# Earlier, split prefetch of the first two gated-attention tiles from the attention phase into the finishing phase

A Trainium2 kernel in raw Bass, reviewed for correctness before it was run.

## The reference

~~~python
import jax, jax.numpy as jnp
from jax import lax
import numpy as np
D_MODEL = 1024
BATCH = 1
SEQ = 2048
DEPTH = 2
DEC_BATCH = 8
DEC_SEQ = 16
PAST_LEN = 256
CHUNK = 64
N_A_LAYERS = DEPTH // 2
N_B_LAYERS = DEPTH - N_A_LAYERS
CONV_WIDTH = 3
D_CONV = D_MODEL
N_HEADS = 16
HEAD_DIM = 64
D_ATTN = N_HEADS * HEAD_DIM
Q_BLOCK = 128
EPS = 1e-6
kernel_name = "yoco_shortconv_stickbreaking_step"
def _rmsnorm(x, g):
    xf = x.astype(jnp.float32)
    y = xf * lax.rsqrt(jnp.mean(xf * xf, axis=-1, keepdims=True) + EPS)
    return (y * g.astype(jnp.float32)).astype(x.dtype)
def _short_conv_mixer(xn, prev, w_in, conv_w, w_out):
    proj = xn @ w_in
    b_gate, c_gate, h, z = jnp.split(proj, 4, axis=-1)
    u = c_gate * h
    T = u.shape[1]
    up = jnp.concatenate([prev.astype(u.dtype), u], axis=1)
    conv = conv_w[0] * up[:, 0:T]
    for i in range(1, CONV_WIDTH):
        conv = conv + conv_w[i] * up[:, i:i + T]
    y = jax.nn.silu(z) * b_gate * conv
    return y @ w_out, up[:, T:]
def _sb_block(q, qpos, k, v, kpos):
    scale = HEAD_DIM ** -0.5
    z = jnp.einsum('bqhd,bkhd->bhqk', q, k, preferred_element_type=jnp.float32) * scale
    causal = kpos[None, :] < qpos[:, None]
    log_keep = jnp.where(causal, jax.nn.log_sigmoid(-z), 0.0)
    rev = lax.cumsum(log_keep, axis=log_keep.ndim - 1, reverse=True)
    after = jnp.concatenate([rev[..., 1:], jnp.zeros_like(rev[..., :1])], axis=-1)
    log_a = jnp.where(causal, jax.nn.log_sigmoid(z) + after, -jnp.inf)
    a = jnp.exp(log_a)
    o = jnp.einsum('bhqk,bkhd->bqhd', a, v.astype(jnp.float32))
    return o.astype(q.dtype)
def _sb_prompt(q, k, v):
    b, T, H, d = q.shape
    nb = T // Q_BLOCK
    pos = jnp.arange(T, dtype=jnp.int32)
    qb = q.reshape(b, nb, Q_BLOCK, H, d)
    qpos = pos.reshape(nb, Q_BLOCK)
    def per_seq(args):
        qs, ks, vs = args
        def per_block(a):
            qblk, qp = a
            return _sb_block(qblk[None], qp, ks[None], vs[None], pos)[0]
        return lax.map(per_block, (qs, qpos))
    out = lax.map(per_seq, (qb, k, v))
    return out.reshape(b, T, H, d)
def _sb_sample(q, k_new, v_new, past_k, past_v):
    past = past_k.shape[1]
    tn = q.shape[1]
    k_all = jnp.concatenate([past_k.astype(k_new.dtype), k_new], axis=1)
    v_all = jnp.concatenate([past_v.astype(v_new.dtype), v_new], axis=1)
    kpos = jnp.arange(past + tn, dtype=jnp.int32)
    qpos = past + jnp.arange(tn, dtype=jnp.int32)
    return _sb_block(q, qpos, k_all, v_all, kpos)
def _trunk(x, conv_prev, past_k, past_v,
           a_norm_pre, a_w_in, a_conv_w, a_w_out, a_norm_post,
           kv_norm, w_k, w_v,
           b_norm_pre, b_w_in, b_w_out, b_norm_post):
    b, T, _ = x.shape
    new_conv = []
    k = v = None
    for layer in range(DEPTH):
        if layer < N_A_LAYERS:
            i = layer
            h, st = _short_conv_mixer(_rmsnorm(x, a_norm_pre[i]), conv_prev[i],
                                      a_w_in[i], a_conv_w[i], a_w_out[i])
            new_conv.append(st)
            x = x + _rmsnorm(h, a_norm_post[i])
        else:
            j = layer - N_A_LAYERS
            if j == 0:
                kv_in = _rmsnorm(x, kv_norm)
                k = (kv_in @ w_k).reshape(b, T, N_HEADS, HEAD_DIM)
                v = (kv_in @ w_v).reshape(b, T, N_HEADS, HEAD_DIM)
            proj = _rmsnorm(x, b_norm_pre[j]) @ b_w_in[j]
            q, z = jnp.split(proj, 2, axis=-1)
            q = q.reshape(b, T, N_HEADS, HEAD_DIM)
            if past_k is None:
                o = _sb_prompt(q, k, v)
            else:
                o = _sb_sample(q, k, v, past_k, past_v)
            h = (jax.nn.silu(z) * o.reshape(b, T, D_ATTN)) @ b_w_out[j]
            x = x + _rmsnorm(h, b_norm_post[j])
    return x, jnp.stack(new_conv, axis=0), k, v
def setup_inputs(seed: int = 0) -> dict:
    key = jax.random.key(seed)
    ks = jax.random.split(key, 20)
    f32 = jnp.float32
    nrm = lambda k, shape, s: jax.random.normal(k, shape, f32) * s
    return {
        "x_prompt": nrm(ks[0], (BATCH, SEQ, D_MODEL), 1.0),
        "x_sample": nrm(ks[1], (DEC_BATCH, DEC_SEQ, D_MODEL), 1.0),
        "state_conv": nrm(ks[2], (N_A_LAYERS, DEC_BATCH, CONV_WIDTH - 1, D_CONV), 1.0),
        "cache_k": nrm(ks[3], (DEC_BATCH, PAST_LEN, N_HEADS, HEAD_DIM), 1.0),
        "cache_v": nrm(ks[4], (DEC_BATCH, PAST_LEN, N_HEADS, HEAD_DIM), 1.0),
        "a_norm_pre": 1.0 + nrm(ks[5], (N_A_LAYERS, D_MODEL), 0.02),
        "a_w_in": nrm(ks[6], (N_A_LAYERS, D_MODEL, 4 * D_CONV), D_MODEL ** -0.5),
        "a_conv_w": nrm(ks[7], (N_A_LAYERS, CONV_WIDTH, D_CONV), CONV_WIDTH ** -0.5),
        "a_w_out": nrm(ks[8], (N_A_LAYERS, D_CONV, D_MODEL), D_CONV ** -0.5),
        "a_norm_post": 1.0 + nrm(ks[9], (N_A_LAYERS, D_MODEL), 0.02),
        "kv_norm": 1.0 + nrm(ks[10], (D_MODEL,), 0.02),
        "w_k": nrm(ks[11], (D_MODEL, D_ATTN), D_MODEL ** -0.5),
        "w_v": nrm(ks[12], (D_MODEL, D_ATTN), D_MODEL ** -0.5),
        "b_norm_pre": 1.0 + nrm(ks[13], (N_B_LAYERS, D_MODEL), 0.02),
        "b_w_in": nrm(ks[14], (N_B_LAYERS, D_MODEL, 2 * D_ATTN), D_MODEL ** -0.5),
        "b_w_out": nrm(ks[15], (N_B_LAYERS, D_ATTN, D_MODEL), D_ATTN ** -0.5),
        "b_norm_post": 1.0 + nrm(ks[16], (N_B_LAYERS, D_MODEL), 0.02),
    }
def reference(x_prompt, x_sample, state_conv, cache_k, cache_v,
              a_norm_pre, a_w_in, a_conv_w, a_w_out, a_norm_post,
              kv_norm, w_k, w_v,
              b_norm_pre, b_w_in, b_w_out, b_norm_post):
    weights = (a_norm_pre, a_w_in, a_conv_w, a_w_out, a_norm_post,
               kv_norm, w_k, w_v, b_norm_pre, b_w_in, b_w_out, b_norm_post)
    conv0 = jnp.zeros((N_A_LAYERS, x_prompt.shape[0], CONV_WIDTH - 1, D_CONV), x_prompt.dtype)
    y_prompt, conv_state_prompt, k_prompt, v_prompt = _trunk(x_prompt, conv0, None, None, *weights)
    y_sample, conv_state_sample, k_sample, v_sample = _trunk(x_sample, state_conv, cache_k, cache_v, *weights)
    return (y_prompt, y_sample, conv_state_prompt, conv_state_sample, k_prompt, v_prompt, k_sample, v_sample)
_drawn_inputs = setup_inputs
def setup_inputs(seed=0):
    import zlib
    import numpy as np
    out = dict(_drawn_inputs(seed))
    spreads = {}
    factors = {'a_norm_post': 3.278, 'kv_norm': 2.886, 'b_norm_pre': 4.149, 'b_norm_post': 4.945}
    for name, (base, spread) in spreads.items():
        noise = np.random.default_rng([zlib.crc32(name.encode()), seed]).standard_normal(out[name].shape)
        drawn = base * np.exp(spread * noise) if base else spread * noise
        out[name] = __import__('jax').numpy.asarray(drawn.astype(out[name].dtype))
    for name, factor in factors.items():
        out[name] = (out[name] * factor).astype(out[name].dtype)
    return out
~~~

## The kernel before

This version passed the check below.

Parts that the change does not touch are left out, as marked.

~~~python
import concourse.bass as bass
from concourse import mybir
from contextlib import ExitStack
import itertools
import numpy as np
F32 = mybir.dt.float32
F32R = mybir.dt.float32r
ALU = mybir.AluOpType
ACT = mybir.ActivationFunctionType
P = 128
D = 1024
KT = D // P
SEQ = 2048
NB, NQ = 8, 16
T = SEQ + NB * NQ
NT = T // P
PAST = 256
H, HD = 16, 64
SCALE = HD ** -0.5
EPS = 1e-6
CW = 3
GROUPS = [(0, 512), (512, 512), (1024, 384), (1408, 384), (1792, 384)]
NG = len(GROUPS)
QT = SEQ // P
QG = 4
NGQ = QT // QG
MASKED = -1e30
# ... lines 28 to 48 left out
def is_sample(j, s, slots=2):
    return isinstance(j, int) and slots * j + s == NT - 1
def apart(eng, passed):
    eng.sem_inc(passed, 1)
def wait_past(eng, sem, count):
    if not (isinstance(count, int) and count <= 0):
        eng.wait_ge(sem, count)
def make_tools(nc, ctx):
    def sb(name, shape, dt=F32):
        return ctx.enter_context(nc.sbuf_tensor(name, shape, dt))
    def pb(name, shape):
        return ctx.enter_context(nc.psum_tensor(name, shape, F32))
    sems = []
    def sem(name):
        sems.append(nc.alloc_semaphore(name))
# ... lines 64 to 71 left out
def phase_norm_in(nc, x_prompt, x_sample, ident, epsb, xh, xl, consts, begin_next, room, pg):
    with ExitStack() as ctx:
        sb, pb, sem, sem2 = make_tools(nc, ctx)
        S = 4
# ... lines 76 to 87 left out
        HK = KT // 2
# ... lines 89 to 169 left out
def stream_room(nc, ctx, tag, n_gains):
    new = lambda name, shape, dt=F32: ctx.enter_context(nc.sbuf_tensor(tag + name, shape, dt))
# ... lines 172 to 202 left out
def weight_stream(pool, n_iter, order, room, raw_loaded, scaled, hi_ready, w_ready, mm_done, passed):
    raw, wh, wl, _ = room
    n = len(order)
    def turn(c, first, last):
        for m, (view, gain) in enumerate(order):
            s, u = m % 2, c * (n // 2) + m // 2
# ... lines 209 to 237 left out
def phase_conv(nc, order, room, pg, st_rows, cw_all, ident, xh, xl, y_t, y_stored, e_stored, conv_p, conv_s):
    with ExitStack() as ctx:
# ... lines 240 to 262 left out
        C, HH, Z, B = range(4)
# ... lines 264 to 365 left out
def out_weights(nc, ctx, tag):
    wh = ctx.enter_context(nc.sbuf_tensor(tag + "wh", [P, KT, D], F32R))
    at = (nc.sbuf_base + 31) // 32 * 32
    ctx.enter_context(nc.sbuf_tensor(tag + "w_room", [P, KT * D], F32))
    raw, wl = (nc.alloc_sbuf_tensor_at(tag + n, [P, KT, D], dt, offset=at) for n, dt in (("raw", F32), ("wl", F32R)))
    return raw, wh, wl
def load_weights(sp, w_out, raw, w_loaded, kts):
    for kt in kts:
        sp.dma_start(raw[:, kt, :], w_out[kt * P:(kt + 1) * P, :]).then_inc(w_loaded[kt], 16)
def phase_out(nc, tag, y_t, y_stored, e_stored, w_out, post_gain, x_prompt, x_sample, ident, epsb, out_prompt, out_sample,
              x32, begin_next):
    with ExitStack() as ctx:
# ... lines 378 to 402 left out
        def _(sp):
            def load_y(j, s):
                sp.dma_start(y_in[:, s, :, :], y_view[:, :, bass.ds((2 * j + s) * P, P)]).then_inc(y_loaded[s], 16)
            def load(j, s):
                if not (isinstance(j, int) and j == 0):
# ... lines 408 to 435 left out
        def _(act):
            def split(j, s):
                act.wait_ge(y_loaded[s], 16 * (j + 1))
                act.wait_ge(mm_done[s], j)
                act.activation(yh[s][:, :, :], y_in[:, s, :, :], ACT.Copy).then_inc(y_hi[s], 1)
            def rms(src, j, s, k):
                act.wait_ge(rstd_ready[s], 2 * j + k)
# ... lines 443 to 451 left out
            def keep(j, s):
                act.wait_ge(turned[s], j + 1)
                act.activation(x32[:, :, bass.ds((2 * j + s) * P, P)], pt[:, s, :, :],
                               ACT.Copy).then_inc(kept[s], 1)
            def high_weights(kts):
                for kt in kts:
                    act.wait_ge(w_loaded[kt], 16)
# ... lines 459 to 465 left out
        def _(dve):
# ... lines 467 to 474 left out
            def tail(j, s):
# ... lines 476 to 484 left out
                dve.tensor_scalar(xs[:, :], xn[:, s, :], rstd[:, s, 1:2], None, ALU.mult).then_inc(scaled, 1)
            def low_weights(kts):
                for kt in kts:
                    dve.wait_ge(w_hi, kt + 1)
# ... lines 489 to 525 left out
Q, Z = 0, 1
PGROUPS = [(0, 448), (448, 448), (896, 448), (1344, 416), (1760, 416)]
PW = 448
NGX = len(PGROUPS)
N_WIDE = len([n for _, n in PGROUPS if n == PW])
def phase_keys(nc, k_v, v_v, qz_v, room, ident, x32, xl, x_d, qh_t, ql_t, kh_t, kl_t, k_prompt, v_prompt, k_sample,
               v_sample, early):
    with ExitStack() as ctx:
# ... lines 534 to 553 left out
        K, V = 0, 1
        X_PARTS = [(0, 2 * i, 2 * i + 2) for i in range(KT // 2)] + [(g, 0, KT) for g in range(1, NG)]
# ... lines 556 to 736 left out
Z_W = 512
ORDER = list(reversed(range(NGQ)))
UNITS = [(g, kp) for g in ORDER for kp in reversed(range(g + 1))]
PIECES = [(u, q) for u in range(len(UNITS)) for q in range(QG)]
BLOCKS = [(u, j) for u in range(len(UNITS)) for j in range(QG)]
N_UNIT, N_PIECE, N_BLOCK = len(UNITS), len(PIECES), len(BLOCKS)
NPAIR = H // 2
LEAD = 3800
PE_AT, ACT_AT, DVE_AT, POOL_AT, SP_AT = 0, 0, 600, 900, 1000
ZS, TS, US, KS, PS, AS, LAG = 2, 3, 4, 4, 8, 4, 2
Q_PAIRS = NPAIR - 2
PARTS = 4
PART_KT = KT // PARTS
FIRST_Q = SEQ - QG * P
V_AT, Q_AT, KH_AT, KL_AT = 0, 4 * SEQ, 8 * SEQ, 12 * SEQ
TOP_SIZE, EARLY_SIZE = 16 * SEQ, 8 * SEQ + 4 * (SEQ - FIRST_Q)
X_AT = 12 * SEQ
X_SIZE = 2 * 2 * (KT // 2) * PW * 4
LATE_SIZE = X_AT + X_SIZE + 3 * PW * 4
# ... lines 756 to 768 left out
PIECE_AT = run_up(piece_width(n) for n in range(N_PIECE))
BLOCK_AT = run_up(QG * P - block_from(b) for b in range(N_BLOCK))
HEAD = BLOCK_AT[-1]
# ... lines 772 to 825 left out
def phase_attend(nc, x_d, qz_v, w_room, qh_t, ql_t, kh_t, kl_t, sz_t, v_prompt, ident, identr, maskr, oa_t, ob_t,
                 late, at_top, early, o_stored, ahead):
    with ExitStack() as ctx:
        sb, pb, sem, sem2 = make_tools(nc, ctx)
        HK = KT // 2
# ... lines 831 to 833 left out
        v2 = [at_top("a_v0", [P, QT, 2, HD], F32R, V_AT), sb("a_v1", [P, QT, 2, HD], F32R)]
        x = late("a_x", [P, PARTS, PART_KT, 2, PW], F32R, X_AT)
        raw, (wh0,), (wl0,), (_, gain) = w_room
        wh, wl = [wh0, sb("a_wh1", [P, KT, P], F32R)], [wl0, sb("a_wl1", [P, KT, P], F32R)]
        v_in = sb("a_v_in", [P, 2, QT, HD])
        a = sb("a_a", [P, US, QG, Z_W])
        keep = sb("a_keep", [P, KS, Z_W + 1])
# ... lines 841 to 844 left out
        qh_out, ql_out, gate = (late("a_" + n, [P, PW], dt, X_AT + X_SIZE + i * PW * 4)
                                for i, (n, dt) in enumerate((("qh_out", F32R), ("ql_out", F32R), ("gate", F32))))
        pz = pb("a_pz", [P, ZS, Z_W])
        pt = pb("a_pt", [P, TS, QG * P])
# ... lines 849 to 851 left out
        assert nc.sbuf_base <= early.top - (TOP_SIZE - EARLY_SIZE)
        passed, passed_sp, q_rest = sem("a_passed"), sem("a_passed_sp"), sem("a_q_rest")
        qk_loaded, v_loaded = sem2("a_qk_loaded"), sem2("a_v_loaded")
        v_hi, v_ready = sem2("a_v_hi"), sem2("a_v_ready")
        z_ready, z_used, scanned, weighted = (sem("a_" + n) for n in ("z_ready", "z_used", "scanned", "weighted"))
        t_ready, at_hi, at_split, av_done = (sem("a_" + n) for n in ("t_ready", "at_hi", "at_split", "av_done"))
        ones_set, unread_set, o_read = sem("a_ones_set"), sem("a_unread_set"), sem("a_o_read")
        x_loaded = sem2("a_x_loaded", PARTS)
        raw_loaded = sem2("a_raw_loaded")
        w_scaled, w_hi, w_ready = ([sem(f"a_w_{n}_{m}") for m in "qz"] for n in ("scaled", "hi", "ready"))
        pq_ready = [sem(f"a_pq_ready_{m}") for m in "qz"]
        x_used = sem2("a_x_used", PARTS - 1) + [pq_ready[Z]]
        q_high, q_low, q_stored = sem("a_q_high"), sem("a_q_low"), sem("a_q_stored")
        z_open, z_gated, z_stored = sem("a_z_open"), sem("a_z_gated"), sem("a_z_stored")
        block = ctx.enter_context(nc.Block())
        def piece(pr, hh, n):
# ... lines 868 to 887 left out
        def all_pairs(eng, behind, do):
            for what, hh, n in schedule(-1, behind):
                if what == "score ahead":
                    do("score", 0, hh, n)
            for pr in range(NPAIR):
                one_pair(pr, behind, do)
        def one_pair(pr, behind, do):
            for what, hh, n in schedule(pr, behind):
                if what == "score ahead":
                    do("score", pr + 1, hh, n)
                else:
                    do(what, pr, hh, n)
        @block.sync
        def _(sp):
            def load(pr, hh):
                rows = bass.ds((2 * pr + hh) * HD, HD)
                for dst, top, bottom in ((q2, qh_t, ql_t), (kh2, kh_t, kh_t), (kl2, kl_t, kl_t)):
                    for part, src in ((slice(0, HD), top), (slice(HD, P), bottom)):
                        sp.dma_start(dst[hh][part, :].bitcast(F32), src[rows, 0:SEQ]).then_inc(qk_loaded[hh], 16)
            def load_v(pr, hh):
                cols = bass.ds((2 * pr + hh) * HD, HD)
                sp.dma_start(v_in[:, hh, :, :], v_prompt[:, cols].rearrange("(b p) d -> p b d", p=P))\
                  .then_inc(v_loaded[hh], 16)
            def load_x(gx, part):
                n = PGROUPS[gx][1]
                sp.dma_start(x[:, part, :, :, 0:n].bitcast(F32),
                             x_d[gx, :, part * PART_KT:(part + 1) * PART_KT, :, 0:n])\
                  .then_inc(x_loaded[part], 16)
            def load_raw(pr):
                for m in gates(pr):
                    col = pr + 2 if m == Q else pr
                    sp.dma_start(raw[:, m, :, :], qz_v[:, :, m, col, :]).then_inc(raw_loaded[m], 16)
            def do(what, pr, hh, n):
                last = is_pair(pr, NPAIR - 1)
                if what == "out":
                    g = n
                    sp.wait_ge(o_read, (2 * pr + hh) * NGQ + ORDER.index(g) + 1)
                    apart(sp, passed_sp)
                    rows, at = bass.ds((2 * pr + hh) * HD, HD), slice(g * QG * P, (g + 1) * QG * P)
                    sp.dma_start(oa_t[rows, at], o_sb[0:HD, g % 2, :]).then_inc(o_stored[g % 2], 16)
                    sp.dma_start(ob_t[rows, at], o_sb[HD:P, g % 2, :]).then_inc(o_stored[g % 2], 16)
                    if g == ORDER[-1] and not last:
                        sp.wait_ge(v_ready[hh], pr + 1)
                        apart(sp, passed_sp)
                        load_v(pr + 1, hh)
                    elif g == ORDER[-1] and hh == 0:
                        ahead.load_weights(sp, range(2))
                elif what == "scored":
                    sp.wait_ge(z_ready, piece(pr, hh, N_PIECE))
                    apart(sp, passed_sp)
                    if not last:
                        if not is_pair(pr, 0):
                            sp.wait_ge(q_stored, 32 * NGX * pr)
                            apart(sp, passed_sp)
                        load(pr + 1, hh)
                    elif hh == 0:
                        ahead.load_weights(sp, range(2, KT))
                    else:
                        ahead.load_sample(sp)
                        sp.wait_ge(z_stored, 16 * NGX * NPAIR)
                        sp.wait_ge(o_stored[ORDER[0] % 2], 32 * ((2 * pr + hh) * (NGQ // 2) + 1))
                        for part in range(PARTS):
                            sp.wait_ge(x_used[part], NGX * NPAIR)
                        apart(sp, passed_sp)
                        for t in range(2):
                            ahead.load_tile(sp, t)
                elif what == "part done":
                    gx, part = hh, n
                    if gx == NGX - 1 and last:
                        return
                    sp.wait_ge(x_used[part], NGX * pr + gx + 1)
                    apart(sp, passed_sp)
                    load_x((gx + 1) % NGX, part)
                elif what == "gate":
                    m, gx = hh, n
                    b0, n_ = PGROUPS[gx]
                    if m == Q:
                        rows = bass.ds((pr + 2) * P, P)
                        sp.wait_ge(q_low, NGX * pr + gx + 1)
                        apart(sp, passed_sp)
                        for src, dst in ((qh_out, qh_t), (ql_out, ql_t)):
                            sp.dma_start(dst[rows, b0:b0 + n_], src[:, 0:n_].bitcast(F32)).then_inc(q_stored, 16)
                    else:
                        sp.wait_ge(z_gated, NGX * pr + gx + 1)
                        apart(sp, passed_sp)
                        sp.dma_start(sz_t[bass.ds(pr * P, P), b0:b0 + n_], gate[:, 0:n_]).then_inc(z_stored, 16)
                elif what == "fetch" and not last:
                    for m in gates(pr):
                        sp.wait_ge(w_ready[m], 2 * pr + 2)
                    apart(sp, passed_sp)
                    load_raw(pr + 1)
            load_x(0, 0)
            for s in range(2):
                sp.wait_ge(early.rows_stored[s], 32 * NG * KT)
            load_v(0, 0)
            for part in range(1, PARTS):
                load_x(0, part)
            early.load_rest(sp, q_rest)
            load(0, 1)
            load_v(0, 1)
            all_pairs(sp, SP_AT, do)
        @block.tensor
        def _(pe):
            pe.sem_inc(t_ready, N_BLOCK)
            pe.sem_inc(av_done, N_BLOCK)
            def score(pr, hh, n):
                u, q = PIECES[n]
                g, kp = UNITS[u]
                i, p0, w = QG * g + q, kp * Z_W, piece_width(n)
                if is_pair(pr, 0) and hh == 0:
                    if n == 0:
                        pe.wait_ge(early.first_loaded, 96)
                    elif g == ORDER[1] and is_diagonal(u) and q == 0:
                        pe.wait_ge(q_rest, 32)
                elif n == 0:
                    pe.wait_ge(qk_loaded[hh], 96 * (pr + hh))
                pe.wait_ge(z_used, piece(pr, hh, n - ZS) + 1 + ZS)
# ... lines 1005 to 1010 left out
            def multiply(pr, hh, b):
                u, j = BLOCKS[b]
                c0, kb = block_from(b), QG * UNITS[u][1] + j
                first, last = is_diagonal(u) and j == 0, ends_group(b)
                if first:
                    wait_past(pe, o_read, (2 * pr + hh) * NGQ + ORDER.index(UNITS[u][0]))
                pe.wait_ge(at_split, blk(pr, hh, b) + 1)
                o = po[:, c0:QG * P]
                pe.matmul(o, v2[hh][:, kb, :, :], ath[:, b % AS, c0:], start=first, stop=False,
                          skip_group_check=True)
                pe.matmul(o, v2[hh][:, kb, :, :], atl[:, b % AS, c0:], start=False, stop=last,
                          skip_group_check=True).then_inc(av_done, 1)
            def value(pr, hh, b):
# ... lines 1024 to 1038 left out
            def chunk(pr, gx, m, part):
                n = PGROUPS[gx][1]
                if part == 0:
                    if m == Z and Q in gates(pr):
                        pe.wait_ge(q_low, NGX * pr + gx + 1)
                    else:
                        wait_past(pe, z_gated, NGX * pr + gx)
                if m == gates(pr)[0]:
                    pe.wait_ge(x_loaded[part], 16 * (NGX * pr + gx + 1))
                if gx == 0 and part % (PARTS // 2) == 0:
                    pe.wait_ge(w_ready[m], 2 * pr + 1 + part // (PARTS // 2))
                for k in range(PART_KT):
                    kt = part * PART_KT + k
# ... lines 1052 to 1054 left out
                    mm = pe.matmul(pq[:, 0:n], wl[m][:, kt, :], x_h, start=False, stop=(kt == KT - 1))
                if part == PARTS - 1:
                    mm.then_inc(pq_ready[m], 1)
                elif m == Z:
                    mm.then_inc(x_used[part], 1)
            def do(what, pr, hh, n):
                if what == "score":
                    score(pr, hh, n)
                elif what == "value":
                    value(pr, hh, n)
                elif what == "chunk":
                    chunk(pr, *hh, n)
            all_pairs(pe, PE_AT, do)
            for b in range(N_BLOCK - LAG, N_BLOCK):
                multiply(NPAIR - 1, 1, b)
        @block.scalar
        def _(act):
# ... lines 1072 to 1090 left out
            def copy_out(pr, hh, b):
                if ends_group(b):
                    g = UNITS[BLOCKS[b][0]][0]
                    act.wait_ge(av_done, blk(pr, hh, b) + 1 + N_BLOCK)
                    wait_past(act, o_stored[g % 2], 32 * ((2 * pr + hh) * (NGQ // 2) + ORDER.index(g) // 2))
                    act.activation(o_sb[:, g % 2, :], po[:, :], ACT.Copy).then_inc(o_read, 1)
            def project_out(pr, m, gx):
                n = PGROUPS[gx][1]
                act.wait_ge(pq_ready[m], NGX * pr + gx + 1)
                if m == Q:
                    wait_past(act, q_stored, 32 * (NGX * pr + gx))
                    act.activation(qh_out[:, 0:n], pq[:, 0:n], ACT.Copy).then_inc(q_high, 1)
                else:
                    wait_past(act, z_stored, 16 * (NGX * pr + gx))
                    act.activation(gate[:, 0:n], pq[:, 0:n], ACT.Sigmoid).then_inc(z_open, 1)
            def do(what, pr, hh, n):
# ... lines 1107 to 1116 left out
        def _(dve):
# ... lines 1118 to 1136 left out
            def project_out(pr, m, gx):
                n = PGROUPS[gx][1]
                if m == Q:
                    dve.wait_ge(q_high, NGX * pr + gx + 1)
                    dve.tensor_tensor(ql_out[:, 0:n], pq[:, 0:n], qh_out[:, 0:n].bitcast(F32),
                                      ALU.subtract).then_inc(q_low, 1)
                else:
                    dve.wait_ge(z_open, NGX * pr + gx + 1)
                    dve.tensor_tensor(gate[:, 0:n], pq[:, 0:n], gate[:, 0:n], ALU.mult).then_inc(z_gated, 1)
            def do(what, pr, hh, n):
                if what == "score":
                    score(pr, hh, n)
                elif what == "value":
                    value(pr, hh, n)
                elif what == "gate":
                    project_out(pr, hh, n)
            dve.memset(unread[:, :], 0.0).then_inc(unread_set, 1)
# ... lines 1154 to 1158 left out
        def _(pool):
            pool.sem_inc(weighted, N_PIECE)
            def score(pr, hh, n):
                u, q = PIECES[n]
                w = piece_width(n) - int(is_diagonal(u))
                if is_pair(pr, 0) and hh == 0 and n == QG:
                    split_v(0, 0)
                part = a[:, unit_slot(hh, u), q, 0:w]
                pool.wait_ge(scanned, piece(pr, hh, n) + 1 + N_PIECE)
                pool.tensor_tensor(part, part, prod[:, n % PS, 1:w + 1], ALU.mult).then_inc(weighted, 1)
            def split_v(pr, hh):
                pool.wait_ge(v_loaded[hh], 16 * (pr + 1))
                apart(pool, passed)
                pool.tensor_copy(v2[hh][:, :, 0, :], v_in[:, hh, :, :]).then_inc(v_hi[hh], 1)
                pool.wait_ge(v_hi[hh], pr + 1)
                pool.tensor_tensor(v2[hh][:, :, 1, :], v_in[:, hh, :, :], v2[hh][:, :, 0, :].bitcast(F32),
                                   ALU.subtract).then_inc(v_ready[hh], 1)
            def value(pr, hh, b):
                if b == N_BLOCK // 2:
                    if hh == 0:
                        pool.wait_ge(av_done, blk(pr, 0, 0) + N_BLOCK)
                        split_v(pr, 1)
                    elif not is_pair(pr, NPAIR - 1):
                        pool.wait_ge(av_done, blk(pr, 1, 0) + N_BLOCK)
                        split_v(pr + 1, 0)
            def split_gate(pr, m, half):
                kts = slice(half * HK, (half + 1) * HK)
                gain_b = gain[:, kts].unsqueeze(2).broadcast_to([P, HK, P])
                w, w_h, w_l = raw[:, m, kts, :], wh[m][:, kts, :], wl[m][:, kts, :]
                if half == 0:
                    wait_past(pool, pq_ready[m], NGX * pr)
                    wait_past(pool, raw_loaded[m], 16 * pr)
                    apart(pool, passed)
                pool.tensor_tensor(w, w, gain_b, ALU.mult).then_inc(w_scaled[m], 1)
                pool.wait_ge(w_scaled[m], 2 * pr + half + 1)
                apart(pool, passed)
                pool.tensor_copy(w_h, w).then_inc(w_hi[m], 1)
                pool.wait_ge(w_hi[m], 2 * pr + half + 1)
                pool.tensor_tensor(w_l, w, w_h.bitcast(F32), ALU.subtract).then_inc(w_ready[m], 1)
            def do(what, pr, hh, n):
                if what == "score":
                    score(pr, hh, n)
                elif what == "value":
                    value(pr, hh, n)
                elif what == "weights":
                    split_gate(pr + n, *hh)
            for done in (w_scaled[Q], w_hi[Q], w_ready[Q]):
                pool.sem_inc(done, 2)
            all_pairs(pool, POOL_AT, do)
class Ahead:
    def __init__(self, sem, sem2, late, at_top, qh_t, ql_t, kh_t, kl_t, cache_k, oa_t, ob_t, sz_t, w_out, x1):
        self.raw, self.wl = (at_top("g_" + n, [P, KT, D], dt, 0) for n, dt in (("raw", F32), ("wl", F32R)))
        self.k_in = late("s_k_in", [P, PAST // P, D], F32, 0)
        self.new = [late("s_" + n, [P, KT, P], F32, (8 + 4 * i) * 1024)
                    for i, n in enumerate(("qh", "ql", "knh", "knl"))]
        self.y_in = late("g_y_in", [P, 2, 3, KT, P], F32, X_AT)
        self.x_io = late("g_x", [P, 2, D], F32, X_AT + 24 * 1024)
        self.w_loaded, self.k_loaded, self.new_loaded = sem2("g_w_loaded", KT), sem("s_k_loaded"), sem("s_new_loaded")
        self.y_loaded, self.x_loaded = sem2("g_y_loaded"), sem2("g_x_loaded")
        self.new_from, self.y_from = (qh_t, ql_t, kh_t, kl_t), (oa_t, ob_t, sz_t)
        self.cache_k, self.w_out, self.x1 = cache_k, w_out, x1
    def load_weights(self, sp, kts):
        for kt in kts:
            sp.dma_start(self.raw[:, kt, :], self.w_out[kt * P:(kt + 1) * P, :]).then_inc(self.w_loaded[kt], 16)
    def load_keys(self, sp, b):
        for kb in range(PAST // P):
            sp.dma_start(self.k_in[:, kb, :], self.cache_k[b, kb * P:(kb + 1) * P, :]).then_inc(self.k_loaded, 16)
    def load_sample(self, sp):
        self.load_keys(sp, 0)
        for dst, src in zip(self.new, self.new_from):
            sp.dma_start(dst[:, :, :], feature_major(src)[:, :, SEQ:T]).then_inc(self.new_loaded, 16)
    def load_y(self, sp, u, s):
        tok = bass.ds((QT - 1 - u) * P, P)
        for i, v in enumerate(self.y_from):
            sp.dma_start(self.y_in[:, s, i, :, :], feature_major(v)[:, :, tok]).then_inc(self.y_loaded[s], 16)
    def load_x(self, sp, u, s):
        sp.dma_start(self.x_io[:, s, :], self.x1[bass.ds((QT - 1 - u) * P, P), :]).then_inc(self.x_loaded[s], 16)
    def load_tile(self, sp, u):
        self.load_y(sp, u, u)
        self.load_x(sp, u, u)
def feature_major(ap):
    return ap.rearrange("(kt p) t -> p kt t", p=P)
def phase_finish(nc, ahead, at_weights, top, cache_v, v_sample, ident, epsb, identr, mask_r, o_stored, post_gain,
                 out_prompt, out_sample):
    with ExitStack() as ctx:
        sb, pb, sem, sem2 = make_tools(nc, ctx)
        NK, KB = PAST + NQ, PAST // P
        HP = KT // 2
        W = HP * P
        PAD = P + 2 * NQ
        NROUND = KB * KT // 4
        raw, wl, k_in, y_in, x_io = ahead.raw, ahead.wl, ahead.k_in, ahead.y_in, ahead.x_io
        qh, ql, knh, knl = ahead.new
        w_loaded, k_loaded, new_loaded = ahead.w_loaded, ahead.k_loaded, ahead.new_loaded
        y_loaded, x_loaded = ahead.y_loaded, ahead.x_loaded
        wh = sb("g_wh", [P, KT, D], F32R)
        gain = sb("g_gain", [P, D])
        yh, yl = ([at_weights(f"g_{n}{s}", [P, KT, P], F32R, (2 * i + s) * KT * P * 4) for s in range(2)]
                  for i, n in enumerate(("yh", "yl")))
        xn = sb("g_xn", [P, D])
        ss, std, rstd = (sb("g_" + n, [P, 2]) for n in ("ss", "std", "rstd"))
        pad_h, pad_l = (sb(f"s_{n}", [P, 2, HP * PAD], F32R) for n in ("pad_h", "pad_l"))
        v_in = sb("s_v_in", [P, KB, D])
        vn_in = sb("s_vn_in", [NQ, D])
        kth, ktl = (sb(f"s_{n}", [P, KT, NK], F32R) for n in ("kth", "ktl"))
        a = sb("s_a", [P, 2, NK])
        keep = sb("s_keep", [P, 2, NK])
        prod = sb("s_prod", [P, 2, NK + 1])
        at = [sb(f"s_at{f}", [P, KB + 1, P]) for f in range(2)]
# ... lines 1268 to 1272 left out
        w_hi, w_lo = sem("g_w_hi"), sem("g_w_lo")
        gain_loaded, passed, passed_sp = sem("g_gain_loaded"), sem("g_passed"), sem("g_passed_sp")
        y_sum, y_whole, y_hi, y_lo = sem2("g_y_sum"), sem2("g_y_whole"), sem2("g_y_hi"), sem2("g_y_lo")
        stored = sem2("g_stored")
# ... lines 1277 to 1285 left out
        block = ctx.enter_context(nc.Block())
        assert NB == KT and QT == 2 * NB
        def rounds(first, end):
            for r in range(first, end):
# ... lines 1290 to 1296 left out
        def is_step(j, *which):
            return isinstance(j, int) and j in which
        @block.sync
        def _(sp):
# ... lines 1301 to 1304 left out
            def step(j):
                if not is_step(j, NB - 1):
                    sp.wait_ge(y_lo[1], j + 1)
                    apart(sp, passed_sp)
                    ahead.load_y(sp, 2 * j + 3, 1)
                if not is_step(j, 0):
                    sp.wait_ge(stored[1], 16 * j)
                    apart(sp, passed_sp)
                    ahead.load_x(sp, 2 * j + 1, 1)
                if not is_step(j, NB - 1):
                    sp.wait_ge(av_done, 2 * j + 2)
                    apart(sp, passed_sp)
                    load_v(j + 1)
                sp.wait_ge(stored[0], 16 * j + 16)
                apart(sp, passed_sp)
                if not is_step(j, NB - 1):
                    ahead.load_x(sp, 2 * j + 2, 0)
                else:
                    sp.dma_start(x_io[:, 0, :], ahead.x1[SEQ:T, :]).then_inc(x_loaded[0], 16)
                if not is_step(j, NB - 2, NB - 1):
                    sp.wait_ge(k_turned, NROUND * j + 2 * NROUND)
                    apart(sp, passed_sp)
                    ahead.load_keys(sp, j + 2)
                if not is_step(j, NB - 1):
                    sp.wait_ge(y_lo[0], j + 2)
                    apart(sp, passed_sp)
                    if is_step(j, NB - 2):
                        sp.dma_start(y_in[:, 0, 2, :, :], feature_major(ahead.y_from[2])[:, :, SEQ:T])\
                          .then_inc(y_loaded[0], 16)
                    else:
                        ahead.load_y(sp, 2 * j + 4, 0)
            load_v(0)
            sp.dma_start(gain[:, :], post_gain.partition_broadcast(P)).then_inc(gain_loaded, 16)
            sp.wait_ge(k_turned, NROUND)
            ahead.load_keys(sp, 1)
            for s in range(2):
                sp.wait_ge(o_stored[s], 32 * H * NGQ // 2)
            sp.wait_ge(y_lo[0], 1)
            ahead.load_y(sp, 2, 0)
# ... lines 1344 to 1486 left out
        def _(act):
# ... lines 1488 to 1502 left out
            def out(b):
                for f in range(2):
                    act.wait_ge(o_turned, 2 * b + f + 1)
                    for top in range(2):
                        rows = slice(top * HD, (top + 1) * HD)
                        mine = pka[rows, f, 0, :].rearrange("p (i g q) -> p i g q", g=2, q=NQ)[:, :, top, :]
                        act.activation(o_t[rows, HP * f:HP * (f + 1), bass.ds(b * NQ, NQ)], mine,
                                       ACT.Copy).then_inc(o_read, 1)
            def high(j, s):
                act.wait_ge(y_whole[s], j + 1)
                if not is_step(j, 0):
                    act.wait_ge(mm_done, 2 * j + s - 1)
                act.activation(yh[s][:, :, :], y_in[:, s, 0, :, :], ACT.Copy).then_inc(y_hi[s], 1)
            def rms(j, s):
                u = 2 * j + s
# ... lines 1518 to 1545 left out
            high_weights(0, KT // 2)
            squash(0)
            high_weights(KT // 2, KT)
            steps(act, step)
            high(NB, 0)
            rms(NB - 1, 1)
            rms(NB, 0)
        @block.vector
        def _(dve):
            def low_keys(b, first, end):
                for r, slot, kb, i0 in rounds(first, end):
                    cols = slice(kb * P, (kb + 1) * P)
                    dve.wait_ge(k_hi, NROUND * b + r + 1)
                    dve.tensor_tensor(ktl[:, i0:i0 + 4, cols], pka[:, slot, :, :],
                                      kth[:, i0:i0 + 4, cols].bitcast(F32), ALU.subtract).then_inc(k_lo, 1)
            def scan(b):
                for f in range(2):
                    dve.wait_ge(z_used, 2 * b + f + 1)
                    dve.tensor_tensor_scan(prod[:, f, 0:NK][:, ::-1], keep[:, f, :][:, ::-1],
                                           keep[:, f, :][:, ::-1], 1.0, ALU.mult, ALU.bypass).then_inc(scanned, 1)
                    dve.wait_ge(scanned, 2 * b + f + 1)
                    dve.tensor_tensor(a[:, f, :], a[:, f, :], prod[:, f, 1:NK + 1], ALU.mult).then_inc(weighted, 1)
            def pick(b):
                for f in range(2):
                    dve.wait_ge(av_done, 2 * b + f + 1)
                    for i in range(HP):
                        rows = slice(2 * NQ * i, 2 * NQ * (i + 1))
                        dve.tensor_copy(own[rows, f, :], pzo[rows, f, i * P:(i + 1) * P]).then_inc(picked, 1)
            def whole(j, s):
                y = y_in[:, s, 0, :, :]
                dve.wait_ge(y_loaded[s], 48 * (j + 1))
                dve.tensor_tensor(y, y, y_in[:, s, 1, :, :], ALU.add).then_inc(y_sum[s], 1)
                dve.wait_ge(y_sum[s], j + 1)
                dve.tensor_tensor(y, y, y_in[:, s, 2, :, :], ALU.mult).then_inc(y_whole[s], 1)
            def whole_sample():
                dve.wait_ge(y_loaded[0], 48 * NB + 16)
                dve.wait_ge(o_read, 4 * NB)
                dve.tensor_tensor(y_in[:, 0, 0, :, :], o_t[:, :, :], y_in[:, 0, 2, :, :], ALU.mult)                   .then_inc(y_whole[0], 1)
            def low(j, s):
                dve.wait_ge(y_hi[s], j + 1)
                dve.tensor_tensor(yl[s][:, :, :], y_in[:, s, 0, :, :], yh[s][:, :, :].bitcast(F32),
                                  ALU.subtract).then_inc(y_lo[s], 1)
            def tail(j, s):
                u = 2 * j + s
                dve.wait_ge(std_ready, u + 1)
                dve.reciprocal(rstd[:, s:s + 1], std[:, s:s + 1]).then_inc(rstd_ready, 1)
                dve.wait_ge(rstd_ready, u + 1)
                dve.scalar_tensor_tensor(xn[:, :], ph[:, s, :], rstd[:, s:s + 1], gain[:, :],
                                         ALU.mult, ALU.mult).then_inc(normed, 1)
                dve.wait_ge(normed, u + 1)
                dve.wait_ge(x_loaded[s], 16 * (j + 1))
                dve.tensor_tensor(x_io[:, s, :], xn[:, :], x_io[:, s, :], ALU.add).then_inc(summed, 1)
            def low_weights(first, end):
                for kt in range(first, end):
                    dve.wait_ge(w_hi, kt + 1)
                    dve.tensor_tensor(wl[:, kt, :], raw[:, kt, :],
                                      wh[:, kt, :].bitcast(F32), ALU.subtract).then_inc(w_lo, 1)
            def step(j):
                if not is_step(j, 0):
                    tail(j - 1, 1)
                    low(j, 1)
                if not is_step(j, NB - 1):
                    low_keys(j + 1, 0, 2)
                tail(j, 0)
                if not is_step(j, NB - 1):
                    low_keys(j + 1, 2, NROUND)
# ... lines 1612 to 1632 left out
def build(nc, x_prompt, x_sample, state_conv, cache_k, cache_v, a_norm_pre, a_w_in, a_conv_w, a_w_out,
# ... lines 1634 to 1639 left out
    def scratch(name, shape):
        return nc.dram_tensor(name, shape, F32, kind="Internal").ap()
    y_t, qh_t, ql_t, kh_t, kl_t, sz_t, oa_t, ob_t = (
        scratch(n, [D, T]) for n in ("y_t", "qh_t", "ql_t", "kh_t", "kl_t", "sz_t", "oa_t", "ob_t"))
    x1 = scratch("x1", [T, D])
    x_d = scratch("x_d", [NGX, P, KT, 2, PW])
    with ExitStack() as ctx:
        sb, pb, sem, sem2 = make_tools(nc, ctx)
# ... lines 1648 to 1674 left out
        with ExitStack() as act_ctx:
            slab_at = (nc.sbuf_base + 31) // 32 * 32
            act_ctx.enter_context(nc.sbuf_tensor("slab", [P, KT * T], F32))
            at_slab = lambda name, dt: nc.alloc_sbuf_tensor_at(name, [P, KT, T], dt, offset=slab_at)
            with ExitStack() as conv_ctx:
                new = lambda name, shape, dt=F32: conv_ctx.enter_context(nc.sbuf_tensor(name, shape, dt))
# ... lines 1681 to 1686 left out
                pg = [conv_ctx.enter_context(nc.psum_tensor(f"c_pg{g}", [P, 512], F32)) for g in range(NG)]
# ... lines 1688 to 1705 left out
        ctx.enter_context(nc.sbuf_tensor("late", [P, LATE_SIZE // 4], F32))
# ... lines 1707 to 1714 left out
_INS = ["x_prompt", "x_sample", "state_conv", "cache_k", "cache_v", "a_norm_pre", "a_w_in", "a_conv_w",
        "a_w_out", "a_norm_post", "kv_norm", "w_k", "w_v", "b_norm_pre", "b_w_in", "b_w_out", "b_norm_post"]
_OUTS = [(1, SEQ, D), (NB, NQ, D), (1, 1, 2, D), (1, NB, 2, D), (1, SEQ, H, HD), (1, SEQ, H, HD),
         (NB, NQ, H, HD), (NB, NQ, H, HD)]
def kernel(**inputs):
# ... lines 1720 to 1727 left out
    args = [nc.dram_tensor("in_" + n, a.shape, F32, kind="ExternalInput").ap() for n, a in arrays.items()]
    args += [nc.dram_tensor(f"out_{i}", s, F32, kind="ExternalOutput").ap() for i, s in enumerate(_OUTS)]
# ... lines 1730 to 1733 left out
~~~

## The change

The finishing phase needs the stored attention halves and the gate for its first two token tiles, and these used to be fetched only after the last scores of the last head pair. The change fetches the first seven feature blocks, the gate and the residual rows as soon as the last gate chunk has been stored and the `x` buffer is no longer read. The eighth block, which holds the last two heads, follows once the last head's first query group has been stored. `load_heads` carries the two parts, and the DVE waits on `y_loaded` are raised by the 32 that the two extra DMAs per tile add.

~~~diff
--- before.py
+++ after.py
@@ -931,8 +931,13 @@
                         apart(sp, passed_sp)
                         load_v(pr + 1, hh)
                     elif g == ORDER[-1] and hh == 0:
                         ahead.load_weights(sp, range(2))
+                    elif g == ORDER[0] and hh == 1:
+                        sp.wait_ge(o_stored[g % 2], 32 * ((2 * pr + hh) * (NGQ // 2) + 1))
+                        apart(sp, passed_sp)
+                        for t in range(2):
+                            ahead.load_heads(sp, t, slice(KT - 1, KT))
                 elif what == "scored":
                     sp.wait_ge(z_ready, piece(pr, hh, N_PIECE))
                     apart(sp, passed_sp)
                     if not last:
@@ -943,15 +948,8 @@
                     elif hh == 0:
                         ahead.load_weights(sp, range(2, KT))
                     else:
                         ahead.load_sample(sp)
-                        sp.wait_ge(z_stored, 16 * NGX * NPAIR)
-                        sp.wait_ge(o_stored[ORDER[0] % 2], 32 * ((2 * pr + hh) * (NGQ // 2) + 1))
-                        for part in range(PARTS):
-                            sp.wait_ge(x_used[part], NGX * NPAIR)
-                        apart(sp, passed_sp)
-                        for t in range(2):
-                            ahead.load_tile(sp, t)
                 elif what == "part done":
                     gx, part = hh, n
                     if gx == NGX - 1 and last:
                         return
@@ -970,8 +968,16 @@
                     else:
                         sp.wait_ge(z_gated, NGX * pr + gx + 1)
                         apart(sp, passed_sp)
                         sp.dma_start(sz_t[bass.ds(pr * P, P), b0:b0 + n_], gate[:, 0:n_]).then_inc(z_stored, 16)
+                        if last and gx == NGX - 1:
+                            sp.wait_ge(o_stored[ORDER[0] % 2], 32 * 2 * pr * (NGQ // 2))
+                            sp.wait_ge(z_stored, 16 * NGX * NPAIR)
+                            for part in range(PARTS):
+                                sp.wait_ge(x_used[part], NGX * NPAIR)
+                            apart(sp, passed_sp)
+                            for t in range(2):
+                                ahead.load_tile(sp, t)
                 elif what == "fetch" and not last:
                     for m in gates(pr):
                         sp.wait_ge(w_ready[m], 2 * pr + 2)
                     apart(sp, passed_sp)
@@ -1232,10 +1238,16 @@
         for i, v in enumerate(self.y_from):
             sp.dma_start(self.y_in[:, s, i, :, :], feature_major(v)[:, :, tok]).then_inc(self.y_loaded[s], 16)
     def load_x(self, sp, u, s):
         sp.dma_start(self.x_io[:, s, :], self.x1[bass.ds((QT - 1 - u) * P, P), :]).then_inc(self.x_loaded[s], 16)
+    def load_heads(self, sp, u, kts):
+        tok = slice((QT - 1 - u) * P, (QT - u) * P)
+        for i, v in enumerate(self.y_from[:2]):
+            sp.dma_start(self.y_in[:, u, i, kts, :], feature_major(v)[:, kts, tok]).then_inc(self.y_loaded[u], 16)
     def load_tile(self, sp, u):
-        self.load_y(sp, u, u)
+        tok = slice((QT - 1 - u) * P, (QT - u) * P)
+        self.load_heads(sp, u, slice(0, KT - 1))
+        sp.dma_start(self.y_in[:, u, 2, :, :], feature_major(self.y_from[2])[:, :, tok]).then_inc(self.y_loaded[u], 16)
         self.load_x(sp, u, u)
 def feature_major(ap):
     return ap.rearrange("(kt p) t -> p kt t", p=P)
 def phase_finish(nc, ahead, at_weights, top, cache_v, v_sample, ident, epsb, identr, mask_r, o_stored, post_gain,
@@ -1572,14 +1584,14 @@
                         rows = slice(2 * NQ * i, 2 * NQ * (i + 1))
                         dve.tensor_copy(own[rows, f, :], pzo[rows, f, i * P:(i + 1) * P]).then_inc(picked, 1)
             def whole(j, s):
                 y = y_in[:, s, 0, :, :]
-                dve.wait_ge(y_loaded[s], 48 * (j + 1))
+                dve.wait_ge(y_loaded[s], 48 * (j + 1) + 32)
                 dve.tensor_tensor(y, y, y_in[:, s, 1, :, :], ALU.add).then_inc(y_sum[s], 1)
                 dve.wait_ge(y_sum[s], j + 1)
                 dve.tensor_tensor(y, y, y_in[:, s, 2, :, :], ALU.mult).then_inc(y_whole[s], 1)
             def whole_sample():
-                dve.wait_ge(y_loaded[0], 48 * NB + 16)
+                dve.wait_ge(y_loaded[0], 48 * NB + 32 + 16)
                 dve.wait_ge(o_read, 4 * NB)
                 dve.tensor_tensor(y_in[:, 0, 0, :, :], o_t[:, :, :], y_in[:, 0, 2, :, :], ALU.mult)                   .then_inc(y_whole[0], 1)
             def low(j, s):
                 dve.wait_ge(y_hi[s], j + 1)
~~~

## The check

The check is the build for the chip, then a run in the instruction-level simulator with its race detector on. The run must end, and the outputs must be finite and agree with the reference within bounds. The ways it can end:

A. it passes
B. a data race: two accesses to the same memory (SBUF, PSUM or DRAM) that nothing orders, a PSUM bank conflict among them
C. a semaphore race: a wait that different increments can meet, or an increment or clear that is not ordered with a wait and can change what the wait sees
D. deadlock or hang: instructions wait on each other for ever, whether the build finds the cycle, the simulator stops, or the run times out
E. NaN or inf turns up in an output or on the way
F. wrong values: finite, but they differ from the reference by more than the check allows
G. a read of memory that was never written or still holds another tile's data, or an access out of bounds
H. the build refuses the kernel: no space, an operand or instruction that the hardware rules do not allow, or a check of the builder such as low-precision accumulation
I. the chip stops the program with an error

## The review, before the run

**New tile load in the "gate" branch.** It is guarded by `last and gx == NGX - 1`.
- The `o_stored[1]` wait is 32·2·7·2 = 896, which is fourteen heads with two odd groups each. ACT's `copy_out` waits for the same 896 before it refills that slot for pair 7, so a later store cannot make up the count.
- `z_stored` ≥ 16·5·8 covers every gate store. `x_used[part]` ≥ 40 covers all PE reads of `x`.
- `x_io` lies over `qh_out`, `ql_out` and part of `gate`. Q work ends with pair 5, and "scored" of pair 6 waits `q_stored` ≥ 960, so that reuse is safe.

**Counts as intended.** Per slot, `load_tile` gives 32 + 16 and the eighth block gives 32, so 80 in all. This matches `48 * (j + 1) + 32` at j = 0. Later `load_y` calls add 48 each, and the sample wait is 48·8 + 32 + 16. These hold only if the eighth block is loaded once.

**Indices.** Tiles 15 and 14 lie in group 3, which is `ORDER[0]`. Heads 14 and 15 are rows 896 to 1023, which is kt 7. `slice(0, KT - 1)` and `slice(KT - 1, KT)` cover all eight blocks.

**The "out" branch (least trust).** The chain is `if g == ORDER[-1] and not last`, then `elif g == ORDER[-1] and hh == 0`, then the new `elif g == ORDER[0] and hh == 1`.
- The second arm needs no `last`, because the first arm has already taken every earlier pair at `g == ORDER[-1]`.
- The new arm tests a different group, g = 3, so the first arm filters nothing for it. "out" runs for every pair, since it is what stores `oa_t` and `ob_t`. The new arm therefore runs in pairs 0 to 7.
- Its wait does not stop it. In pair 0 it asks `o_stored[1]` ≥ 32·(1·2 + 1) = 96, and the three stores issued by then meet that.

**What the early loads hit.** `y_in` and the live `x` buffer both start at `X_AT`.
- With 4096 bytes per i and 12288 per slot, block 7 is written at bytes 3584–4095, 7680–8191, 15872–16383 and 19968–20479.
- One part of `x` is 2·2·448·4 = 7168 bytes, so these writes fall in parts 0, 1 and 2.
- In pair 0 the PE still runs Q and Z chunks over those parts, and SP still refills them through `load_x`.
- The PE waits only `x_loaded[part]`. `load_x` waits only `x_used`. Nothing in this phase waits `y_loaded`, and the new arm waits neither `x_used` nor `x_loaded`. Issue on the same SP queue does not order these two DMA writes; the Trainium skill's page on DMA bandwidth and descriptors says that only the completion semaphore does.

**Further damage.**
- Pair 0 reads rows 896–1023 of `oa_t` and `ob_t`, which pair 7 writes much later. The source is unwritten DRAM, so NaN may enter `x` and then `pq`.
- `y_loaded` gains 8·32 instead of 32. It ends at 304 per slot rather than 80, so the finishing waits could pass before their data lands.

**Which shows first.** The conflicting access to `x` occurs in pair 0, either at the DMA itself or at the next PE chunk or refill. The surplus on `y_loaded` matters only in the finishing phase. A NaN check or a refusal of the unwritten source could come first if the early DMA happens to meet no recent reader. The race detector is the likeliest to report.

**Other points.** No new wait depends on later SP work, so a deadlock is unlikely. Shapes and dtypes match, so the build should accept it.

Chances: A 3%, B 70%, C 3%, D 2%, E 10%, F 3%, G 8%, H 1%, I 0%.

Forecast: B

## The result

The version produced NaN or inf.

~~~text
NonfiniteError: oa_t has 16384 nan elements, 100%
~~~

## The repair

A later version passed the same check. Against the failing version:

~~~diff
--- before.py
+++ after.py
@@ -926,19 +926,19 @@
                     rows, at = bass.ds((2 * pr + hh) * HD, HD), slice(g * QG * P, (g + 1) * QG * P)
                     sp.dma_start(oa_t[rows, at], o_sb[0:HD, g % 2, :]).then_inc(o_stored[g % 2], 16)
                     sp.dma_start(ob_t[rows, at], o_sb[HD:P, g % 2, :]).then_inc(o_stored[g % 2], 16)
                     if g == ORDER[-1] and not last:
                         sp.wait_ge(v_ready[hh], pr + 1)
                         apart(sp, passed_sp)
                         load_v(pr + 1, hh)
                     elif g == ORDER[-1] and hh == 0:
                         ahead.load_weights(sp, range(2))
-                    elif g == ORDER[0] and hh == 1:
+                    elif g == ORDER[0] and hh == 1 and last:
                         sp.wait_ge(o_stored[g % 2], 32 * ((2 * pr + hh) * (NGQ // 2) + 1))
                         apart(sp, passed_sp)
                         for t in range(2):
                             ahead.load_heads(sp, t, slice(KT - 1, KT))
                 elif what == "scored":
                     sp.wait_ge(z_ready, piece(pr, hh, N_PIECE))
                     apart(sp, passed_sp)
                     if not last:
                         if not is_pair(pr, 0):
~~~

## Why

The fault is the guard of the new arm in SP's "out" branch:

`elif g == ORDER[0] and hh == 1:`

It does not ask for the last pair. The first arm, `if g == ORDER[-1] and not last`, takes earlier pairs only for group 0. The new arm tests group 3, since `ORDER` runs 3, 2, 1, 0, so nothing before it filters the pair out. `all_pairs` calls `one_pair` for every `pr` in `range(NPAIR)`, and the "out" branch stores the attention output of every pair. The arm is therefore first reached in pair 0, at head 1's group 3.

Its wait cannot hold it back. With `pr` 0 and `hh` 1 it asks for `o_stored[1]` ≥ 32·(1·2 + 1) = 96. Group 3 and group 1 of head 0 and group 3 of head 1 each add 32. All three have been issued by then, the last one just above in the same call.

The arm then calls `ahead.load_heads(sp, t, slice(KT - 1, KT))`. Its first DMA takes its source from `y_from[0]`, which is `oa_t`, at kt 7: rows 896 to 1023 and 128 token columns of group 3. Those rows belong to heads 14 and 15, and only pair 7 writes them. By this point only rows 0 to 127 of the group's columns have been stored. The simulator fills memory that was never written with NaN, so the whole source is NaN.

The message fits in size as well: 128 rows · 128 columns = 16384 elements, 100% NaN. The seven-block load in `load_tile` would read 114688 elements from `oa_t`, and the eight-block `load_y` would read 131072. Of the code shown, only the one-block call matches.

The repair adds `and last` to that guard and changes nothing else. The arm now runs once, in pair 7, and waits for `o_stored[1]` ≥ 32·(15·2 + 1) = 992. That count needs group 3 of both head 14 and head 15 to have been stored, so both halves of the block exist before they are read.

This cures the fault rather than silencing the check. It also removes two other consequences of the seven extra runs:
- block 7 of `y_in` being written over the live `x` buffer at `X_AT`;
- the count on `y_loaded`, which would have stood at 8·32 + 48 = 304 per slot after this phase instead of the 80 that `whole` expects at j = 0.

The rest of the change stands as it was in the version that passed and has no part in the failure: the load moved into the "gate" branch, the split in `load_heads` and `load_tile`, and the waits raised by 32.

The evidence leaves two points open. The message does not say which of the two tiles was being read; code order puts `t` = 0 first. The run stopped before showing whether the race detector would have reported the overlap with `x`, so that remains not run.

## On a chip

Yes, by the code. The seven early runs would put unwritten DRAM contents over parts 0, 1 and 2 of `x` while the tensor engine still uses that buffer, and the surplus on `y_loaded` would let the finishing waits pass before their data has landed. The Trainium skill's page on DMA bandwidth and descriptors says that only the full completion count shows that data has landed; no chip run is shown.

## The review in hindsight

The review named the cause: the new arm lacks `last`, runs in pairs 0 to 7, and in pair 0 reads rows that pair 7 writes much later. It chose B instead of E.

The step that went wrong was the ranking: "so NaN may enter `x` and then `pq`", followed by "The race detector is the likeliest to report." It treated the NaN as something that might spread later, and treated a check at the source as dependent on the early DMA meeting no recent reader.

The two events were not equally pinned down. On its first run the arm's first DMA reads 16384 elements of `oa_t` that no instruction has yet written, so the NaN is certain and present at the source. For the clash on `x` the review left open whether the conflicting access came at that DMA or at a later chunk or refill. The review already had the facts for this: the rows, the writing pair, and that the source was unwritten. It did not carry them through to the first operand of the first DMA.

## What to carry to other kernels

When an arm is added to an `if`/`elif` chain inside a loop, check which iterations the earlier arms really remove for the new condition; a neighbour may omit a guard only because an earlier arm implies it. Evaluate the new arm's wait at the first iteration that reaches it, since a count computed from the loop index can be met there. When a prefetch can run too early, look first at its source: if that is scratch memory not yet written, the simulator can report NaN on the read itself, before any clash at the destination.
